# Six-phase forward pass: Mamba, feed-forward, attention and gated linear recurrence

A Trainium2 kernel in Tile, and a series of changes to it. Each change is traced through the code, then its result is given.

The kernel runs T = 256 tokens of width 1024 through six phases, keeping the residual `x` in SBUF. Weights stream in chunks through `load_chunk`; `split` turns each piece into a high part `wh` and a remainder `wl`, and the matmuls accumulate high and low products in one-bank PSUM tiles from `ps()`. Every group of weight matmuls ends in `step`, which runs the delayed callbacks in `q`, splits further pieces, issues modulation work through `ada` and pops a unit from `bg`. `pipe` fills `bg` with software-pipelined stages, the deepest stage first within a unit unless `first` names another. Data hazards and slot reuse are ordered by the framework's semaphores, and ScalarE table loads are kept in place by the manual edges that `table` and `act` add.

## The inputs

The reference program's inputs, by name, type and shape:

~~~text
x: float32 [1, 256, 1024]
ssm_ln_g: float32 [1, 1024]
ssm_in_w: float32 [1, 1024, 5152]
ssm_conv_w: float32 [1, 4, 3072]
ssm_conv_b: float32 [1, 3072]
ssm_dt_bias: float32 [1, 32]
ssm_a_log: float32 [1, 32]
ssm_d: float32 [1, 32]
ssm_norm_g: float32 [1, 2048]
ssm_out_w: float32 [1, 2048, 1024]
kv_ln_g: float32 [1024]
kv_w: float32 [1024, 2048]
k_norm_g: float32 [64]
rel_bias: float32 [32, 8]
attn_ln_g: float32 [1, 1024]
q_w: float32 [1, 1024, 1024]
q_norm_g: float32 [1, 64]
lam_vecs: float32 [1, 4, 64]
subln_g: float32 [1, 128]
attn_out_w: float32 [1, 1024, 1024]
ffn_ln_g: float32 [2, 1024]
ffn_up_w: float32 [2, 1024, 5632]
ffn_conv_w: float32 [2, 3, 5632]
ffn_conv_b: float32 [2, 5632]
ffn_down_w: float32 [2, 2816, 1024]
c_2: float32 [1, 1024]
w_ada_2: float32 [1, 1024, 6144]
b_ada_2: float32 [1, 6144]
g_mix_2: float32 [1, 1024]
w_in_2: float32 [1, 1024, 5448]
b_in_2: float32 [1, 5448]
rel_bias_2: float32 [32, 8]
conv_rnn_w_2: float32 [1, 4, 1024]
conv_rnn_b_2: float32 [1, 1024]
w_rg_2: float32 [1, 8, 128, 128]
b_rg_2: float32 [1, 1024]
w_ig_2: float32 [1, 8, 128, 128]
b_ig_2: float32 [1, 1024]
lru_lambda_2: float32 [1, 1024]
w_o_attn_2: float32 [1, 512, 1024]
w_o_rnn_2: float32 [1, 1024, 1024]
w_out_2: float32 [1, 1024, 1024]
g_ffn_2: float32 [1, 1024]
w_up_2: float32 [1, 1024, 5632]
conv_ffn_w_2: float32 [1, 3, 5632]
conv_ffn_b_2: float32 [1, 5632]
w_down_2: float32 [1, 2816, 1024]
g_final_2: float32 [1024]
~~~

## The kernel

This version passes the check below. Parts that the changes do not touch are left out, as marked.

~~~python
import math
from collections import deque
from contextlib import ExitStack
import numpy as np
import concourse.bass as bass
import concourse.tile as tile
from concourse import mybir
F32 = mybir.dt.float32
F32R = mybir.dt.float32r
AF = mybir.ActivationFunctionType
ALU = mybir.AluOpType
AX = mybir.AxisListType
PSUM = bass.MemoryType.PSUM
DRAM = bass.MemoryType.DRAM
D, T, KT = 1024, 256, 8
DI, HM, GM = 2048, 32, 4
FF, NF = 2816, 22
EPS = 1e-6
LAM_INIT = 0.8 - 0.6 * math.exp(-0.3)
NEG = -1e30
PHASES = ("mamba", "ffn0", "attn", "ffn1", "dsa", "ffn2")
CHUNK = 2048
QK = 2
SQ = 2
BH = 2
SOLO = 3
PARJ = 6
NP = 2
POOLED = {"ffn": (1, 3, 5, 7, 9, 11), "mamba": (1, 3, 5)}
DEFER = {"mamba": 2, "ffn": 8}
YP_ = 4
ND = 0
ZB = 10
GDV = ()
NAB = 3
BSP = 1
ADL = 8
LEADS = {"dsa": [3] * 6, "ffn": [4,3,3,2,2,2,2,3,3,3,4,4,4,4]}
O5 = 2
NRAW = 4
ADA_RATE = (0.3, 0.8, 1.0)
ADA_ORDER = list(range(8, 16)) + list(range(8)) + list(range(16, 48))
ATTN_ORDER = [("k", 0), ("q", 0), ("k", 1), ("q", 1), ("v", 0), ("v", 1), ("k", 2), ("q", 2),
              ("k", 3), ("q", 3), ("v", 2), ("v", 3)]
def _rows(k0, n):
    return [[(128 * k, 128 * k + 128)] for k in range(k0, k0 + n)]
def _plan(phases):
    P = []
    def b8(src, c0, w=128):
        P.append((src, _rows(0, 8), [(c0, c0 + w)]))
    def down(src, nk):
        for m in range(8):
            k = 0
            while k < nk:
                n = min(8, nk - k)
                P.append((src, _rows(k, n), [(128 * m, 128 * m + 128)]))
                k += n
    def ffn(up, dn):
        for j in range(NF):
            b8(up, 128 * j)
            b8(up, FF + 128 * j)
        down(dn, NF)
    def forma(src, c0, n):
        for c in range(n):
            for h in range(2):
                P.append((src, _rows(4 * h, 4), [(c0 + 256 * c, c0 + 256 * c + 256)]))
# ... lines 67 to 120 left out
_PC = {}
_PN = [0]
# ... lines 123 to 125 left out
    def add(n, w):
        _PC[n] = (_PN[0], w)
        _PN[0] += w
# ... lines 129 to 139 left out
NPAR = _PN[0]
C_ID, C_U, C_SL, C_OH = 0, 128, 256, 384
NCON = 384 + 256
# ... lines 143 to 157 left out
class Net:
    NS = 5
    RB = 4
    def __init__(self, ctx, tc, a, phases, dbg=None):
# ... lines 162 to 169 left out
        P = lambda n, b, **k: ctx.enter_context(tc.tile_pool(name=n, bufs=b, **k))
# ... lines 171 to 179 left out
        self.par = self.cp.tile([128, NPAR], F32, name="par")
        self.con = self.cp.tile([128, NCON], F32, name="con")
        self.x = self.cp.tile([128, 8, T], F32, name="x")
        self.half = self.cp.tile([128, 8], F32, name="half")
# ... lines 184 to 188 left out
        self.onec = self.cp.tile([128, 1], F32, name="onec")
        nc.vector.memset(self.onec, 1.0)
        e = _PC["kv_ln_g"][0]
        nc.scalar.dma_start(self.par[:, 0:e], a["par"][:, 0:e])
        xv = a["xT"].rearrange("p (k t) -> p k t", k=8)
        for h in range(4):
            nc.sync.dma_start(self.x[:, 2 * h:2 * h + 2, :], xv[:, 2 * h:2 * h + 2, :])
        self.ident = self.con[:, C_ID:C_ID + 128]
        self.ones = self.onec
        self.raw, self.spl = {}, {}
        self.ns, self.nu = 0, 0
        self.bg = deque()
        self.q = []
        self.sched = {}
        self.adaq, self.rate = None, 0
        self.now = 0
        for j in range(min(self.RB, len(self.chunks))):
            self.load_chunk(j)
            if j == 0:
                nc.sync.dma_start(self.con[:, 0:C_OH], a["con"][:, 0:C_OH])
        self.raws = []
    def load_chunk(self, j):
        c = self.chunks[j]
        w = self.a["w"]
        t = self.rawp.tile([128, CHUNK], F32, name="raw")
        self.nc.sync.dma_start(t[:, :c["n"]], bass.AP(tensor=w.tensor, offset=w.offset + 128 * c["off"],
                                                      ap=[[c["n"], 128], [1, c["n"]]]))
        self.raw[j] = t
        if j == min(PARJ, len(self.chunks) - 1):
            e = _PC["kv_ln_g"][0]
            self.nc.sync.dma_start(self.par[:, e:], self.a["par"][:, e:])
            self.nc.sync.dma_start(self.con[:, C_OH:], self.a["con"][:, C_OH:])
    def split(self, pool=False):
        i = self.ns
        if i >= len(self.pieces):
            return
        self.ns += 1
        nc = self.nc
        j, off = self.where[i]
        n = self.pieces[i][3] * self.pieces[i][4]
        src = self.raw[j][:, off:off + n]
        wh = self.whp.tile([128, 1024], F32R, name="wh")
        wl = self.wlp.tile([128, 1024], F32R, name="wl")
        nc.scalar.activation(wh[:, :n], src, AF.Copy)
        if pool:
            nc.gpsimd.tensor_tensor(wl[:, :n], src, wh[:, :n].bitcast(F32), op=ALU.subtract)
        else:
            self.pace = nc.vector.tensor_tensor(wl[:, :n], src, wh[:, :n].bitcast(F32), op=ALU.subtract)
        self.spl[i] = (wh, wl)
        if i == self.chunks[j]["p"][-1][0]:
            del self.raw[j]
            if j + self.RB < len(self.chunks):
                self.load_chunk(j + self.RB)
    def piece(self, src):
        i = self.nu
        while self.ns <= i:
            self.split()
        self.nu += 1
        assert self.pieces[i][0] == src, (self.pieces[i], src)
        return self.spl.pop(i)
    def table(self, name):
        if name == self.tname:
            return
        self.tname = name
        p = self.nc.scalar.preload_act_table_set(name)
        for i in self.tuse:
            self.after(p, i)
        self.tload, self.tuse = p, [p]
    def after(self, later, earlier):
        self.tc.add_manual_dep(later.ins, earlier.ins.name,
                               mybir.DependencyInfo(mybir.DependencyClass.NoSync, mybir.DependencyReason.DATA),
                               reason="order of the tables")
    def act(self, out, in_, func, **k):
        i = self.nc.scalar.activation(out, in_, func, **k)
        self.after(i, self.tload)
        self.tuse.append(i)
        return i
    def rsqrt(self, out, in_, n):
        nc = self.nc
        nc.vector.tensor_scalar(out, in_, 1.0 / n, EPS, op0=ALU.mult, op1=ALU.add)
        nc.gpsimd.tensor_tensor(out, out, self.half[:, 0:out.shape[1]], op=ALU.pow)
    def later(self, n, fn):
        self.q.append([n, fn])
    def step(self, bg=1):
        self.q, q = [], self.q
        for n, fn in q:
            if n <= 1:
                fn()
            else:
                self.q.append([n - 1, fn])
        for fn in self.sched.pop(self.now, ()):
            fn()
        self.now += 1
        self.since += 1
        lead = LEADS.get(self.part_of, ())
        lead = lead[self.since - 1] if self.since <= len(lead) else self.NS
        for _ in range(2):
            if self.ns < self.nu + lead:
                self.split(self.since in POOLED.get(self.part_of, ()))
        if self.adaq:
            self.ada(self.rate)
        for _ in range(bg):
            if self.bg:
                self.bg.popleft()()
    def at(self, n, fn):
        assert n >= self.now
        self.sched.setdefault(n, []).append(fn)
    def rest(self):
        for n in sorted(self.sched):
            for fn in self.sched.pop(n):
                fn()
    def flush(self):
        while self.q:
            self.q, q = [], self.q
            for n, fn in q:
                if n <= 1:
                    fn()
                else:
                    self.q.append([n - 1, fn])
    def drain(self):
        while self.bg:
            self.bg.popleft()()
    def pipe(self, n, stages, first=None):
        order = list(range(len(stages)))[::-1]
        if first is not None:
            order.remove(first)
            order.insert(0, first)
        for t in range(n + len(stages) - 1):
            todo = [(stages[s], t - s) for s in order if 0 <= t - s < n]
            def unit(todo=todo):
                for fn, i in todo:
                    fn(i)
            self.bg.append(unit)
    def ps(self):
        return self.mm.tile([128, 512], F32, name="mm")
    def ax(self):
        return self.axp.tile([128, 512], F32, name="ax")
    def P(self, n, i=0, w=1):
        o, _ = _PC[n]
        return self.par[:, o + i:o + i + w]
    def mmB(self, out, src, kx, xh, xl, first, last, m=128):
        wh, wl = self.piece(src)
        n = len(kx)
# ... lines 332 to 337 left out
    def raw_tile(self):
        return self.xp.tile([128, 2, 8, T + 2], F32R, name="rw")
    def shift_cols(self, rw, sh):
        nc = self.nc
        nc.vector.memset(rw[:, :, :, T:T + 2].bitcast(F32), 0.0)
        nc.scalar.activation(rw[:, 0, :, T], sh, AF.Copy)
        nc.vector.tensor_tensor(rw[:, 1, :, T], sh, rw[:, 0, :, T].bitcast(F32), op=ALU.subtract)
    def mkraw(self, k):
        nc = self.nc
        for h, l, g in self.raws:
            nc.scalar.activation(h[:, k, 0:T], self.x[:, k, :], AF.Copy, scale=g(k))
            nc.vector.scalar_tensor_tensor(l[:, k, 0:T], self.x[:, k, :], g(k), h[:, k, 0:T].bitcast(F32),
                                           op0=ALU.mult, op1=ALU.subtract)
    def tileR(self, src, rw, shift, post, m=128, bg=1):
# ... lines 352 to 358 left out
        def f():
            u = self.tp.tile([128, T], F32, name="ru", bufs=3)[0:m, :]
            nc.vector.tensor_tensor(u, pt[:, 0:T], self.rsb[0:m, :], op=ALU.mult)
            if shift:
                c = self.tp.tile([128, 1], F32, name="rc", bufs=3)[0:m, :]
                nc.scalar.activation(c, pt[:, T:T + 1], AF.Copy)
                nc.scalar.activation(u, u, AF.Identity, bias=c)
            post(u)
        self.later(1, f)
        self.step(bg)
    def tileB(self, src, nk, xh, xl, post, m=128, bg=1, delay=1):
        pt = self.ps()[0:m, 0:T]
        k = 0
        while k < nk:
            n = min(8, nk - k)
            self.mmB(pt, src, range(k, k + n), xh, xl, k == 0, k + n == nk, m)
            k += n
            if k >= nk:
                self.later(delay, lambda: post(pt))
            self.step(bg)
    def square(self, k, last=False):
        nc = self.nc
        if k == 0:
            self.acc = self.tp.tile([128, T], F32, name="sqacc", bufs=1)
            nc.scalar.activation(self.acc, self.x[:, 0, :], AF.Square)
            return
        s = self.tp.tile([128, T], F32, name="sq")
        nc.scalar.activation(s, self.x[:, k, :], AF.Square)
        if k == 7:
            self.sq7 = s
        else:
            nc.gpsimd.tensor_tensor(self.acc, self.acc, s, op=ALU.add)
    def rstd_bc(self, parts, n, bcast=True):
        nc = self.nc
        st = self.ax()
        for i, p in enumerate(parts):
            for tt in range(2):
                nc.tensor.matmul(st[:, tt:tt + 1], p[:, tt * 128:tt * 128 + 128], self.ones,
                                 start=(i == 0 and tt == 0), stop=i == len(parts) - 1, skip_group_check=True)
        rs = self.tp.tile([128, 2], F32, name="rs")
        self.rsqrt(rs, st[:, 0:2], n)
        self.rs = rs
        if not bcast:
            return None
        bc = self.ax()
        for tt in range(2):
            nc.tensor.matmul(bc[:, tt * 128:tt * 128 + 128], rs[:, tt:tt + 1].to_broadcast([128, 128]),
                             self.ident, start=True, stop=True)
        return bc[:, 0:T]
    def split_act(self, y, h, l):
        self.nc.scalar.activation(h, y, AF.Copy)
        self.nc.vector.tensor_tensor(l, y, h.bitcast(F32), op=ALU.subtract)
    def xn(self, i=0):
        h = self.xp.tile([128, 8, T], F32R, name=f"xh{i}")
        l = self.xp.tile([128, 8, T], F32R, name=f"xl{i}")
        return h, l
    def norm(self, g, shift=None):
        nc = self.nc
        h, l = self.xn()
        def start():
            bc = self.rstd_bc([self.acc, self.sq7], D)
            self.rsb = self.tp.tile([128, T], F32, name="rsb", bufs=1)
# ... lines 421 to 426 left out
        def part(k):
            y = self.tp.tile([128, T], F32, name="ny")
# ... lines 429 to 439 left out
        return h, l
    def add_x(self, m, pt, scale=None):
        nc = self.nc
        if scale is None:
            nc.vector.tensor_tensor(self.x[:, m, :], pt, self.x[:, m, :], op=ALU.add)
        else:
            nc.vector.scalar_tensor_tensor(self.x[:, m, :], pt, scale, self.x[:, m, :], op0=ALU.mult, op1=ALU.add)
        self.square(m)
        self.mkraw(m)
    def start_dsa(self):
        nc, P = self.nc, self.P
        la = self.la = self.cp.tile([128, 4, 8], F32, name="la")
# ... lines 452 to 461 left out
    def ada_start(self, pool):
        nc = self.nc
        self.adap = pool
        self.mod = self.cp.tile([128, 48], F32, name="mod")
        self.part = self.cp.tile([128, 2, 48], F32, name="mod_parts")
        self.sc = pool.tile([128, D], F32, name="silu_c", bufs=1)
        c = self.a["c"]
        nc.sync.dma_start(self.sc, bass.AP(tensor=c.tensor, offset=c.offset, ap=[[0, 128], [1, D]]))
        self.act(self.sc, self.sc, AF.Silu)
        self.adaq = deque((m, h) for m in ADA_ORDER for h in range(2))
        self.due = 0.0
    def ada(self, n):
        nc, w = self.nc, self.a["wada"]
        self.due += n
        while self.adaq and self.due >= 1:
            self.due -= 1
            m, h = self.adaq.popleft()
            t = self.adap.tile([128, D // 2], F32, name="ada")
            nc.sync.dma_start(t, bass.AP(tensor=w.tensor, offset=w.offset + (2 * m + h) * 65536,
                                         ap=[[D // 2, 128], [1, D // 2]]))
            i = nc.vector.scalar_tensor_tensor(t, t, 1.0, self.sc[:, h * 512:h * 512 + 512], op0=ALU.mult, op1=ALU.mult,
                                               accum_out=self.part[:, h, m:m + 1])
            self.after(i, self.pace)
            if h == 1:
                nc.vector.scalar_tensor_tensor(self.mod[:, m:m + 1], self.part[:, 0, m:m + 1], self.part[:, 1, m:m + 1],
                                               self.P("b_ada_2", m), op0=ALU.add, op1=ALU.add)
    def out(self, name, ap):
        if name in self.dbg:
            self.nc.gpsimd.dma_start(self.dbg[name], ap)
    def mamba(self, pool, nxt):
        nc = self.nc
        P, ident = self.P, self.ident
        U = self.con[:, C_U:C_U + 128]
        SL = self.con[:, C_SL:C_SL + 128]
# ... lines 496 to 498 left out
        tl = lambda n, s, b=1, d=F32: pool.tile(s, d, name=n, bufs=b)
        dt = tl("dt", [128, 2, 32])
        acs = tl("acs", [128, 3, 32])
        scr = self.dr.tile([32, 256], F32, name="acs_scr")
        BC = tl("BC", [128, 8, T])
        CB = tl("CB", [128, 4, 3, 128])
# ... lines 505 to 543 left out
        def conv_post(ct, dest, cb=None):
            def post(pt):
                cv = self.tp.tile([128, T], F32, name="cv", bufs=3)
                w = lambda k: P("ssm_conv_w", k * 24 + ct)
                nc.scalar.activation(cv, pt, AF.Identity, scale=w(3), bias=P("ssm_conv_b", ct))
                for d in range(1, 4):
                    nc.vector.scalar_tensor_tensor(cv[:, d:], pt[:, :T - d], w(3 - d), cv[:, d:],
                                                   op0=ALU.mult, op1=ALU.add)
                def act():
                    self.act(dest, cv, AF.Silu)
                    if cb is not None:
                        self.later(1, cb)
                self.later(1, act)
# ... lines 557 to 573 left out
        xs = self.xp.tile([128, 16, T], F32, name="rw")
# ... lines 575 to 579 left out
        E, M, XD, ABC, YP = {}, {}, {}, {}, {}
        yh01 = tl("yh01", [128, 8, T], d=F32R)
        yl01 = tl("yl01", [128, 8, T], d=F32R)
        late = {}
        def yt(t):
            if t < 8:
                return yh01[:, t, :], yl01[:, t, :]
            if not late:
                late["h"], late["l"] = self.xn()
            return late["h"][:, t - 8, :], late["l"][:, t - 8, :]
        def s0(t):
            a = tl("abc", [128, 2, T], 3)
            nc.scalar.dma_start(a, bass.AP(tensor=scr.tensor, offset=scr.offset + 512 * t,
                                           ap=[[0, 128], [256, 2], [1, 256]]))
            ABC[t] = a
        def s1(t):
            a = ABC.pop(t)
            e = tl("E", [128, 2, 3, 128], 2)
            for h in range(2):
                H = 2 * t + h
# ... lines 600 to 609 left out
            E[t] = (e, p)
        def s2(t):
            e, p = E.pop(t)
            xd = tl("xd", [128, 2, 2, 64], 3)
# ... lines 614 to 618 left out
            for h in range(2):
                nc.vector.tensor_tensor(mv[:, h, 0:3:2], e[:, h, 0:3:2, :], CB[:, t // 4, 0:3:2, :], op=ALU.mult)
            nc.gpsimd.tensor_tensor(mv[:, :, 1], e[:, :, 1, :], CB[:, t // 4, 1:2, :].to_broadcast([128, 2, 128]),
                                    op=ALU.mult)
            M[t], XD[t] = m, xd
        def s3(t):
            m, xd = M.pop(t), XD.pop(t)
            p = self.ax()
            for h in range(2):
                o = p[64 * h:64 * h + 64, :]
                nc.tensor.matmul(o[:, 0:128], xd[:, 0, h, :], m[:, h, 0:128], start=True, stop=True)
                nc.tensor.matmul(o[:, 128:256], xd[:, 0, h, :], m[:, h, 128:256], start=True, stop=False)
                nc.tensor.matmul(o[:, 128:256], xd[:, 1, h, :], m[:, h, 256:384], start=False, stop=True)
            YP[t] = p
        def s4(t):
            p = YP.pop(t)
            nc.vector.scalar_tensor_tensor(xs[:, t, :], xs[:, t, :], P("ssm_d", t), p[:, 0:256],
                                           op0=ALU.mult, op1=ALU.add)
        def zpost(t):
            def post(pt):
                z[t] = tl("z", [128, T], ZB)
                self.act(z[t], pt, AF.Tanh, scale=0.5)
                nc.vector.scalar_tensor_tensor(z[t], z[t], 1.0, pt, op0=ALU.add, op1=ALU.mult)
            return post
        def s5(t):
            e = nc.vector if t % 4 in GDV else nc.gpsimd
            e.tensor_tensor(xs[:, t, :], xs[:, t, :], z[t], op=ALU.mult)
            nc.scalar.activation(z[t], xs[:, t, :], AF.Square)
        def s6(t):
            if t % 4 < 3:
                return
            bc = self.rstd_bc([z.pop(i) for i in range(t - 3, t + 1)], 2048)
            for i in range(t - 3, t + 1):
                h, l = yt(i)
                nc.vector.scalar_tensor_tensor(xs[:, i, :], xs[:, i, :], hg[:, i:i + 1], bc, op0=ALU.mult, op1=ALU.mult)
                nc.scalar.activation(h, xs[:, i, :], AF.Copy)
                (nc.gpsimd if i % 4 < YP_ else nc.vector).tensor_tensor(l, xs[:, i, :], h.bitcast(F32), op=ALU.subtract)
        self.table("exp_and_others")
        hg = tl("hg", [128, 16])
        nc.vector.tensor_scalar(hg, P("ssm_norm_g", 0, 16), 0.5, None, op0=ALU.mult)
        self.pipe(16, [s0, s1, s2, s3, s4, s5, s6])
        for t in range(16):
            self.tileB("ssm_in_w", 8, xh, xl, zpost(t))
        yH = lambda k: yt(k)[0]
        yL = lambda k: yt(k)[1]
        pts = [self.tileB_f("ssm_out_w", 0, 8, 16, yH, yL) for m in range(NAB)]
        self.flush()
        self.drain()
        self.out("y", xs)
        nxt()
        for m in range(8):
            post = lambda pt, m=m: self.add_x(m, pt)
            if m < NAB:
                self.tileB_f("ssm_out_w", 8, 16, 16, yH, yL, post, pts[m])
            else:
                self.tileB_f("ssm_out_w", 0, 16, 16, yH, yL, post)
        self.flush()
    def tileB_f(self, src, k, end, nk, fh, fl, post=None, pt=None, bg=1):
        nc = self.nc
        if pt is None:
            pt = self.ps()[0:128, 0:T]
        while k < end:
            n = min(8, nk - k)
            wh, wl = self.piece(src)
            for a in range(n):
                h, l = wh[:, a * 128:a * 128 + 128], wl[:, a * 128:a * 128 + 128]
                nc.tensor.matmul(pt, h, fh(k + a), start=k + a == 0, stop=False)
                nc.tensor.matmul(pt, h, fl(k + a), start=False, stop=False)
                nc.tensor.matmul(pt, l, fh(k + a), start=False, stop=k + a == nk - 1)
            k += n
            if k >= nk:
                self.later(1, lambda: post(pt))
            self.step(bg)
        return pt
    def ffn(self, pool, up, down, gs, cw, cb, gate_first, nxt, shift=None, scale=None):
        nc, P = self.nc, self.P
        rw = self.rw
        self.table("silu_and_others")
        self.rate = ADA_RATE[0]
        self.since, self.part_of = 0, "ffn"
        xh, xl = self.norm(gs, shift=shift)
        hh = pool.tile([128, NF, T], F32R, name="hh", bufs=1)
        hl = pool.tile([128, NF, T], F32R, name="hl", bufs=1)
        cv = {}
        def conv(j, half):
            ct = j + NF * half
            def post(pt):
                w = lambda k: P(cw, k * 44 + ct)
                c = pool.tile([128, T], F32, name=f"cv{half}", bufs=3)
                nc.scalar.activation(c, pt, AF.Identity, scale=w(2), bias=P(cb, ct))
                for d in (1, 2):
                    nc.vector.scalar_tensor_tensor(c[:, d:], pt[:, :T - d], w(2 - d), c[:, d:],
                                                   op0=ALU.mult, op1=ALU.add)
                cv[j, half] = c
                if half == 1:
                    self.later(1, lambda: comb(j))
            return post
        def comb(j):
            g, u = (cv.pop((j, 0)), cv.pop((j, 1))) if gate_first else (cv.pop((j, 1)), cv.pop((j, 0)))
            self.last = self.act(g, g, AF.Silu)
            nc.vector.tensor_tensor(u, g, u, op=ALU.mult)
            self.later(1, lambda: self.split_act(u, hh[:, j, :], hl[:, j, :]))
        for j in range(NF):
            for half in range(2):
                if 2 * j + half < NRAW:
                    self.tileR(up, rw, shift is not None, conv(j, half))
                else:
                    self.tileB(up, 8, xh, xl, conv(j, half))
        self.flush()
        self.rate = ADA_RATE[1]
        nxt()
        for m in range(8):
            self.tileB(down, NF, hh, hl, lambda pt, m=m: self.add_x(m, pt, scale and scale(m)))
        self.flush()
    def bias_scr(self, name):
        nc = self.nc
        scr = self.dr.tile([8, 128, 384], F32, name=name + "_scr")
        row = self.dr.tile([8, 384], F32, name=name + "_row")
        def rows():
            p = self.ax()
            nc.tensor.matmul(p[0:8, 0:256], self.P(name, 0, 8)[0:32, :], self.con[0:32, C_OH:C_OH + 256],
                             start=True, stop=True)
            r = self.tp.tile([8, 384], F32, name="rev")
            nc.gpsimd.memset(r[:, 256:384], NEG)
            nc.scalar.activation(r[:, 0:256], p[0:8, 0:256], AF.Copy, scale=8.0)
            nc.gpsimd.dma_start(row, r)
        def copies(h):
            nc.gpsimd.dma_start(scr[h:h + BH].rearrange("h p c -> p h c"),
                                bass.AP(tensor=row.tensor, offset=row.offset + 384 * h, ap=[[0, 128], [384, BH], [1, 384]]))
        return scr, [rows] + [lambda h=h: copies(h) for h in range(0, 8, BH)]
    def bias_load(self, t, scr, h0, nh):
        nc = self.nc
        o = scr.offset + h0 * 128 * 384 + 127
        hs = 128 * 384
        nc.scalar.dma_start(t[:, :, 0:128], bass.AP(tensor=scr.tensor, offset=o + 128, ap=[[383, 128], [hs, nh], [1, 128]]))
        nc.scalar.dma_start(t[:, :, 128:384], bass.AP(tensor=scr.tensor, offset=o, ap=[[383, 128], [hs, nh], [1, 256]]))
    def attn(self, pool, nxt):
        nc, P, ident = self.nc, self.P, self.ident
        tl = lambda n, s, b=1, d=F32: pool.tile(s, d, name=n, bufs=b)
        self.table("exp_and_others")
        self.rate = ADA_RATE[2]
        self.since, self.part_of = 0, "attn"
        scr, units = self.scr1
        self.drain()
        lam2 = tl("lam2", [128, 2, 64])
# ... lines 764 to 796 left out
        def v_post(w, c, pt):
            for tt in range(2):
                nc.scalar.activation(v[:, tt, c * 256:c * 256 + 256], pt[:, tt * 256:tt * 256 + 256], AF.Copy,
                                     scale=rs[:, tt:tt + 1])
        def qk_post(w, c, pt):
            u = tl("u" + w, [128, 2, 4, 64], 2)
            for tt in range(2):
                nc.scalar.activation(u[:, tt].rearrange("p h d -> p (h d)"), pt[:, tt * 256:tt * 256 + 256], AF.Copy,
                                     scale=rs[:, tt:tt + 1])
            sq = tl("usq", [128, 2, 4, 64], 1)
            nc.scalar.activation(sq.rearrange("p a h d -> p (a h d)"), u.rearrange("p a h d -> p (a h d)"), AF.Square)
            ss = tl("uss", [128, 8], 2)
            nc.vector.tensor_reduce(ss, sq.rearrange("p a h d -> p (a h) d"), axis=AX.X, op=ALU.add)
            self.rsqrt(ss, ss, 64)
            self.later(QK, lambda: qk_post2(w, c, u, ss))
        def qk_post2(w, c, u, ss):
            uf = u.rearrange("p a h d -> p (a h) d")
            nc.vector.tensor_tensor(uf, uf, ss.rearrange("p (h o) -> p h o", o=1).to_broadcast([128, 8, 64]), op=ALU.mult)
            p = self.ax()
            for h in range(2):
                for tt in range(2):
                    nc.tensor.transpose(p[:, h * 256 + tt * 128:h * 256 + tt * 128 + 128],
                                        u[:, tt, 2 * h:2 * h + 2, :].rearrange("p h d -> p (h d)"), ident)
            t = tl("T" + w, [128, 2, T], 2)
            nc.scalar.activation(t.rearrange("p h t -> p (h t)"), p, AF.Copy, scale=P("k_norm_g" if w == "k" else "q_norm_g"))
            tT[w, c] = t
        S, L, AT, TT_, OS = {}, {}, {}, {}, {}
        oh, ol = tl("oh", [128, 8, T], d=F32R), tl("ol", [128, 8, T], d=F32R)
        BI = {}
        def a0(h):
            S[h] = []
            BI[h] = tl("bias", [128, 1, 384], 3)
            self.bias_load(BI[h], scr, h, 1)
            for c in range(2):
                p = self.ax()
# ... lines 832 to 859 left out
        def a3(h):
            l = AT.pop(h)
            p = self.ax()
            for b in range(3):
                nc.tensor.transpose(p[:, b * 128:b * 128 + 128], l[:, 0, b * 128:b * 128 + 128], ident)
            at = tl("at", [128, 384], 5)
            nc.scalar.activation(at, p[:, 0:384], AF.Copy)
            TT_[h] = at
# ... lines 868 to 880 left out
        def a5(h):
# ... lines 882 to 887 left out
            y = self.tp.tile([128, T], F32, name="ny")
# ... lines 889 to 915 left out
    def dsa(self, pool, nxt):
        nc, P, ident = self.nc, self.P, self.ident
        tl = lambda n, s, b=1, d=F32: pool.tile(s, d, name=n, bufs=b)
# ... lines 919 to 925 left out
        W = "w_in_2"
# ... lines 927 to 933 left out
        wi = tl("wi", [128, 2, 8])
        def biased(dest, bi, then=None):
            def post(pt):
                nc.scalar.activation(dest, pt, AF.Identity, bias=P("b_in_2", bi)[0:dest.shape[0], :])
                if then:
                    self.later(1, then)
            return post
        def v_tr():
            p = self.ax()
            for tt in range(2):
                nc.tensor.transpose(p[:, tt * 128:tt * 128 + 128], vT[:, tt * 128:tt * 128 + 128], ident)
            nc.scalar.activation(vt.rearrange("p a d -> p (a d)"), p[:, 0:256], AF.Copy)
        def ki_dup():
            nc.gpsimd.dma_start(kid[64:128, :], kw[0:64, :])
            p = self.ax()
            for tt in range(2):
                nc.tensor.transpose(p[:, tt * 8:tt * 8 + 8], kw[64:72, tt * 128:tt * 128 + 128], ident[64:72, 64:72])
            nc.vector.tensor_scalar(wi.rearrange("p a h -> p (a h)"), p[:, 0:16], 8 ** -0.5, None, op0=ALU.mult)
# ... lines 952 to 959 left out
        R = {}
        NC_ = -1e38
        DEAD = -3e38
# ... lines 963 to 980 left out
        def c2():
            nc.gpsimd.affine_select(sco[:, 0:128], sco[:, 0:128], [[-1, 128]], ALU.is_ge, NC_, base=0, channel_multiplier=1)
            nc.gpsimd.affine_select(sco[:, 128:384], sco[:, 128:384], [[-1, 256]], ALU.is_ge, NC_, base=128,
                                    channel_multiplier=1)
        def c3():
            m8 = [tl(f"m8{qt}", [128, 8], 2) for qt in range(2)]
            r = ((0, 128), (128, 384))
            for qt, (b, e) in enumerate(r):
                nc.vector.max(m8[qt], sco[:, b:e])
            for qt, (b, e) in enumerate(r):
                nc.vector.match_replace(sco[:, b:e], m8[qt], sco[:, b:e], DEAD)
        def c4():
            self.out("sel", sco)
            nc.vector.tensor_scalar(sco, sco, DEAD, NEG, op0=ALU.not_equal, op1=ALU.mult)
        heads = [t + 4 * s for t in range(4) for s in range(2)]
        S, L, TT_, BI = {}, {}, {}, {}
# ... lines 997 to 1038 left out
        OHL = []
# ... lines 1040 to 1052 left out
        gab = self.xp.tile([128, 16, T], F32, name="rw")
        ga, gb = gab[:, 0:8, :], gab[:, 8:16, :]
        yg = tl("yg", [128, 8, T])
        def xr_post(t):
            def post(pt):
                u = tl("xru", [128, T], 2)
                w = lambda k: P("conv_rnn_w_2", k * 8 + t)
                nc.scalar.activation(u, pt, AF.Identity, bias=P("b_in_2", 11 + t))
                nc.vector.tensor_scalar(xc[:, t, :], u, w(3), P("conv_rnn_b_2", t), op0=ALU.mult, op1=ALU.add)
                for d in range(1, 4):
                    nc.vector.scalar_tensor_tensor(xc[:, t, d:], u[:, :T - d], w(3 - d), xc[:, t, d:],
                                                   op0=ALU.mult, op1=ALU.add)
            return post
        def gates(t):
            wg = tl("wg", [128, 2, 128], 2)
            nc.gpsimd.dma_start(wg, self.a["wgates"][:, t * 256:t * 256 + 256].rearrange("p (a d) -> p a d", a=2))
            for a, (dst, bn) in enumerate(((rr, "b_rg_2"), (ii, "b_ig_2"))):
                p = self.ax()
                nc.tensor.matmul(p[:, 0:T], wg[:, a, :], xc[:, t, :], start=True, stop=True)
                self.act(dst[:, t, :], p[:, 0:T], AF.Sigmoid, bias=P(bn, t))
        def ga_post(t):
            def post(pt):
                self.act(ga[:, t, :], pt, AF.Sigmoid, bias=P("b_in_2", 27 + t))
                gates(t)
            return post
        bgb = tl("bgb", [128, 8])
        nc.vector.tensor_scalar(bgb, P("b_in_2", 35, 8), 0.5, None, op0=ALU.mult)
        def gb_post(t):
            return lambda pt: self.act(gb[:, t, :], pt, AF.Tanh, scale=0.5, bias=bgb[:, t:t + 1])
        def lru1(t):
            th = tl("th", [128, T], 2)
            nc.vector.tensor_scalar(rr[:, t, :], rr[:, t, :], nsp(t), None, op0=ALU.mult)
            self.act(th, rr[:, t, :], AF.Tanh, scale=-1.0)
            self.act(rr[:, t, :], rr[:, t, :], AF.Exp)
            nc.scalar.activation(yg[:, t, :], rr[:, t, :], AF.Square)
            nc.vector.scalar_tensor_tensor(yg[:, t, :], yg[:, t, :], 1.0, th, op0=ALU.add, op1=ALU.mult)
        def lru2():
            self.table("sqrt_and_others")
            for t in range(0, 8, SQ):
                y = yg[:, t:t + SQ, :].rearrange("p a t -> p (a t)")
                self.act(y, y, AF.Sqrt)
        def lru3(t):
            nc.vector.tensor_tensor(ii[:, t, :], ii[:, t, :], xc[:, t, :], op=ALU.mult)
            nc.vector.tensor_tensor(ii[:, t, :], ii[:, t, :], yg[:, t, :], op=ALU.mult)
            nc.vector.tensor_tensor_scan(xc[:, t, :], rr[:, t, :], ii[:, t, :], 0.0, op0=ALU.mult, op1=ALU.add)
        self.pipe(8, [c0, c1])
        self.bg.append(c2)
        for _ in range(8):
            self.bg.append(c3)
        self.bg.append(c4)
        self.bg.append(lambda: None)
        for t in range(8):
            self.tileB(W, 8, xh, xl, xr_post(t))
        self.table("sigmoid_and_others")
        for t in range(8):
            self.tileB(W, 8, xh, xl, ga_post(t))
        self.flush()
        self.table("exp_and_others")
        while len(self.bg) > 1:
            self.bg.popleft()()
        self.pipe(8, [a0, a1, a2, a3], first=1)
        for t in range(8):
            self.later(2 + t, lambda t=t: lru1(t))
        for t in range(8):
            self.tileB(W, 8, xh, xl, gb_post(t))
        self.flush()
        self.drain()
        self.out("o2", o_sb)
        lru2()
        self.bg.extend([lambda t=t: lru3(t) for t in range(8)])
        for t in range(4):
            self.later(1 + t, lambda t=t: a4(t))
        self.table("gelu_apprx_tanh_and_others")
        def yr_post(t):
            def post(pt):
                g = tl("th", [128, T], 2)
                self.act(g, pt, AF.Gelu_apprx_tanh, bias=P("b_in_2", 19 + t))
                nc.vector.tensor_tensor(yg[:, t, :], xc[:, t, :], g, op=ALU.mult)
            return post
        for t in range(8):
            self.tileB(W, 8, xh, xl, yr_post(t), delay=2)
        self.flush()
        self.out("rnn", yg)
# ... lines 1136 to 1138 left out
        for t in range(8):
            self.split_act(yg[:, t, :], rh[:, t, :], rl[:, t, :])
        mh = pool.tile([128, 8, T], F32R, name="rr", bufs=1)
        ml = pool.tile([128, 8, T], F32R, name="ii", bufs=1)
        for m in range(8):
            pa = self.ps()[:, 0:T]
            self.mmB(pa, "w_o_attn_2", range(4), OHL[0], OHL[1], True, True)
            self.step()
            pr = self.ps()[:, 0:T]
            self.mmB(pr, "w_o_rnn_2", range(8), rh, rl, True, True)
            def post(m=m, pa=pa, pr=pr):
                t1 = tl("mt1", [128, T], 2)
                nc.vector.tensor_tensor(t1, pa, ga[:, m, :], op=ALU.mult)
                t2 = tl("mt2", [128, T], 2)
                nc.vector.scalar_tensor_tensor(t2, gb[:, m, :], 1.0, pr, op0=ALU.add, op1=ALU.mult)
                nc.vector.scalar_tensor_tensor(t1, t2, 0.5, t1, op0=ALU.mult, op1=ALU.add)
                self.later(1, lambda: self.split_act(t1, mh[:, m, :], ml[:, m, :]))
            self.later(1, post)
            self.step()
        self.flush()
        nxt()
        for m in range(8):
            self.tileB("w_out_2", 8, mh, ml, lambda pt, m=m: self.add_x(m, pt, self.mod[:, 16 + m:17 + m]))
        self.flush()
    def final(self):
# ... lines 1164 to 1166 left out
        for k in range(8):
            dg = self.tp.tile([128, 128], F32, name="ny")
# ... lines 1169 to 1173 left out
        y = self.xp.tile([128, 2, D], F32, name="rw")
# ... lines 1175 to 1182 left out
    def run(self):
# ... lines 1184 to 1187 left out
        def nxt_of(name):
            def f():
                i = ph.index(name) + 1 if name else 0
                self.raws = []
                if i == len(ph):
                    return
                n = ph[i]
                rw = self.rw = self.raw_tile()
                if n in gains:
                    g = lambda k: P(gains[n], k)
                else:
                    a, gp = (8, "g_mix_2") if n == "dsa" else (32, "g_ffn_2")
                    gm = self.gm = self.cp.tile([128, 8], F32, name="gm" + n)
                    nc.vector.scalar_tensor_tensor(gm, self.mod[:, a:a + 8], 1.0, P(gp, 0, 8), op0=ALU.add, op1=ALU.mult)
                    self.shift_cols(rw, self.mod[:, a - 8:a])
                    g = lambda k: gm[:, k:k + 1]
                self.raws.append((rw[:, 0], rw[:, 1], g))
                if n == "attn":
                    self.rq = self.xn()
                    self.raws.append((*self.rq, lambda k: P("attn_ln_g", k)))
            return f
        self.mods = mods
        with ExitStack() as es:
# ... lines 1211 to 1217 left out
            if mods and not set(ph) & {"mamba", "ffn0", "attn", "ffn1"}:
                self.table("silu_and_others")
                self.ada_start(es.enter_context(tc.tile_pool(name="ada", bufs=2)))
                self.ada(100)
            nxt_of(None)()
            for k in range(8):
                self.mkraw(k)
                if k == 3:
                    self.split()
            self.split()
            self.split()
            for k in range(8):
                self.square(k)
            for _ in range(self.NS - 3):
                self.split()
            if "mamba" in ph and mods:
                self.start_dsa()
            if "mamba" in ph:
                with tc.tile_pool(name="mamba", bufs=1) as p:
                    self.mamba(p, nxt_of("mamba"))
            self.out("x1", self.x)
            if mods and self.adaq is None:
                ap = es.enter_context(tc.tile_pool(name="ada", bufs=2))
                self.bg.extend([lambda: None] * ADL + [lambda: self.ada_start(ap)])
            for n, s in (("attn", "scr1"), ("dsa", "scr2")):
                if n in ph:
                    for u in getattr(self, s)[1]:
                        self.bg.extend([u] + [lambda: None] * BSP)
            for name, out in (("ffn0", "x2"), ("attn", "x3"), ("ffn1", "x4")):
                if name in ph:
                    with tc.tile_pool(name=name, bufs=1) as p:
                        if name == "attn":
                            self.attn(p, nxt_of(name))
                        else:
                            l = name[-1]
                            self.ffn(p, "ffn_up_w" + l, "ffn_down_w" + l, lambda k: P("ffn_ln_g" + l, k),
                                     "ffn_conv_w" + l, "ffn_conv_b" + l, True, nxt_of(name))
                self.out(out, self.x)
            if mods:
                self.ada(len(self.adaq))
        if "dsa" in ph:
            with tc.tile_pool(name="dsa", bufs=1) as p:
                self.dsa(p, nxt_of("dsa"))
        self.out("x5", self.x)
        if "ffn2" in ph:
            with tc.tile_pool(name="ffn2", bufs=1) as p:
# ... lines 1264 to 1268 left out
def _col(v):
    return np.asarray(v).reshape(-1, 128).T
def _pack_params(i):
    t = np.zeros((128, NPAR), np.float32)
    def put(n, a, rows=128):
        o, w = _PC[n]
        t[:rows, o:o + w] = a
# ... lines 1276 to 1284 left out
    for n, s in (("k_norm_g", i["k_norm_g"]), ("q_norm_g", i["q_norm_g"][0])):
        put(n, np.tile(np.asarray(s), 2)[:, None])
# ... lines 1287 to 1314 left out
def _sources(i):
    g = lambda n: np.asarray(i[n])
    return {"ssm_in_w": g("ssm_in_w")[0], "ssm_out_w": g("ssm_out_w")[0], "kv_w": g("kv_w"), "q_w": g("q_w")[0],
            "attn_out_w": g("attn_out_w")[0], "ffn_up_w0": g("ffn_up_w")[0], "ffn_up_w1": g("ffn_up_w")[1],
            "ffn_down_w0": g("ffn_down_w")[0], "ffn_down_w1": g("ffn_down_w")[1], "w_in_2": g("w_in_2")[0],
            "w_o_attn_2": g("w_o_attn_2")[0], "w_o_rnn_2": g("w_o_rnn_2")[0], "w_out_2": g("w_out_2")[0],
            "w_up_2": g("w_up_2")[0], "w_down_2": g("w_down_2")[0]}
# ... lines 1322 to 1354 left out
def kernel(**inputs):
# ... lines 1356 to 1359 left out
    for n, a in host_arrays(inputs).items():
        arrays[f"in_{n}_dram"] = a
        args[n] = nc.dram_tensor(f"in_{n}_dram", a.shape, mybir.dt.from_np(a.dtype), kind="ExternalInput").ap()
    args["out"] = nc.dram_tensor("out_0_dram", (T, D), F32, kind="ExternalOutput").ap()
# ... lines 1364 to 1368 left out
~~~

## The check

Each version is built for the chip and then run in the instruction-level simulator with its race detector on. The run must end, and the outputs must be finite and agree with the reference within bounds. A version can fail by a data race (a PSUM bank conflict among them), a semaphore race, a deadlock, NaN or inf, wrong values, a read of memory that it has not written, or a refusal by the build. The simulator fills memory that was never written with NaN and refuses most reads of bytes that still belong to an earlier tile. Tile gives a tile its slot at its first write; tiles of one tag take their slots in the order in which the code first writes them, while other ready work may be reordered; a deadlock over slots is found when the kernel is built.

## Change 1, to the kernel above

~~~diff
--- before.py
+++ after.py
@@ -20,15 +20,16 @@
 NEG = -1e30
 PHASES = ("mamba", "ffn0", "attn", "ffn1", "dsa", "ffn2")
 CHUNK = 2048
-QK = 2
+QK = 3
+ZA = (1, 2)
 SQ = 2
 BH = 2
 SOLO = 3
 PARJ = 6
 NP = 2
-POOLED = {"ffn": (1, 3, 5, 7, 9, 11), "mamba": (1, 3, 5)}
+POOLED = {"ffn": (1, 3, 5, 7, 9, 11), "mamba": (1, 3, 5, *range(22, 44, 4))}
 DEFER = {"mamba": 2, "ffn": 8}
-YP_ = 4
+YP_ = 2
 ND = 0
 ZB = 10
 GDV = ()
@@ -38,7 +39,7 @@
 LEADS = {"dsa": [3] * 6, "ffn": [4,3,3,2,2,2,2,3,3,3,4,4,4,4]}
 O5 = 2
 NRAW = 4
-ADA_RATE = (0.3, 0.8, 1.0)
+ADA_RATE = (0.3, 1.0, 0.8)
 ADA_ORDER = list(range(8, 16)) + list(range(8)) + list(range(16, 48))
 ATTN_ORDER = [("k", 0), ("q", 0), ("k", 1), ("q", 1), ("v", 0), ("v", 1), ("k", 2), ("q", 2),
               ("k", 3), ("q", 3), ("v", 2), ("v", 3)]
@@ -398,8 +399,9 @@
         rs = self.tp.tile([128, 2], F32, name="rs")
         self.rsqrt(rs, st[:, 0:2], n)
         self.rs = rs
-        if not bcast:
-            return None
+        return self.bcast(rs) if bcast else None
+    def bcast(self, rs):
+        nc = self.nc
         bc = self.ax()
         for tt in range(2):
             nc.tensor.matmul(bc[:, tt * 128:tt * 128 + 128], rs[:, tt:tt + 1].to_broadcast([128, 128]),
@@ -640,14 +642,23 @@
                 self.act(z[t], pt, AF.Tanh, scale=0.5)
                 nc.vector.scalar_tensor_tensor(z[t], z[t], 1.0, pt, op0=ALU.add, op1=ALU.mult)
             return post
+        RS = {}
         def s5(t):
             e = nc.vector if t % 4 in GDV else nc.gpsimd
             e.tensor_tensor(xs[:, t, :], xs[:, t, :], z[t], op=ALU.mult)
             nc.scalar.activation(z[t], xs[:, t, :], AF.Square)
+            if t % 4 in ZA:
+                b = t - t % 4
+                nc.gpsimd.tensor_tensor(z[b], z[b], z[t], op=ALU.add)
         def s6(t):
             if t % 4 < 3:
                 return
-            bc = self.rstd_bc([z.pop(i) for i in range(t - 3, t + 1)], 2048)
+            self.rstd_bc([z[i] for i in range(t - 3, t + 1) if i % 4 not in ZA], 2048, bcast=False)
+            RS[t] = self.rs
+        def s7(t):
+            if t % 4 < 3:
+                return
+            bc = self.bcast(RS[t])
             for i in range(t - 3, t + 1):
                 h, l = yt(i)
                 nc.vector.scalar_tensor_tensor(xs[:, i, :], xs[:, i, :], hg[:, i:i + 1], bc, op0=ALU.mult, op1=ALU.mult)
@@ -656,7 +667,7 @@
         self.table("exp_and_others")
         hg = tl("hg", [128, 16])
         nc.vector.tensor_scalar(hg, P("ssm_norm_g", 0, 16), 0.5, None, op0=ALU.mult)
-        self.pipe(16, [s0, s1, s2, s3, s4, s5, s6])
+        self.pipe(16, [s0, s1, s2, s3, s4, s5, s6, s7])
         for t in range(16):
             self.tileB("ssm_in_w", 8, xh, xl, zpost(t))
         yH = lambda k: yt(k)[0]
@@ -811,7 +822,7 @@
             self.later(QK, lambda: qk_post2(w, c, u, ss))
         def qk_post2(w, c, u, ss):
             uf = u.rearrange("p a h d -> p (a h) d")
-            nc.vector.tensor_tensor(uf, uf, ss.rearrange("p (h o) -> p h o", o=1).to_broadcast([128, 8, 64]), op=ALU.mult)
+            nc.gpsimd.tensor_tensor(uf, uf, ss.rearrange("p (h o) -> p h o", o=1).to_broadcast([128, 8, 64]), op=ALU.mult)
             p = self.ax()
             for h in range(2):
                 for tt in range(2):
~~~

The change sums two of each four squared z tiles into z[b] on GpSimd, splits the gated norm into s6 and s7, moves the qk_post2 scaling to GpSimd and retunes constants such as QK. Two things are to be checked: whether the two slots of uss and u suffice with QK at 3, and whether rstd_bc counts every squared z tile of a group exactly once.

`uss` has two slots shared by k and q; `uk` and `uq` have two each. The last reader of `ss` is the multiply in `qk_post2`, and the last readers of `u` are the transposes after it. That multiply needs only its own `u` and `ss`, both written in `qk_post`, and `later` keeps the `qk_post2` calls in order. A third tile's first write therefore waits for work that never waits for it, whether `QK` is 2 or 3. Both operands are SBUF tiles, so GpSimd can reach them.

With `ZA = (1, 2)`, `s5(1)` and `s5(2)` add their squares into `z[0]` in units 6 and 7. `s6(3)`, in unit 9, passes `z[0]` and `z[3]`: three squares plus one, each counted once. The Trainium skill's page "PSUM — Partial Sum Buffer" says that a matmul without the first flag overwrites where the bit is clear, so the second column starts clean too. The divisor 2048 is 4 × 512, because `z` holds twice the gate. `s7(3)` reads `RS[3]` in unit 10, after `s6(3)` set it.

Verdict: it passes the check.

Result: the version passed the check.

## Change 2, on top of change 1

~~~diff
--- before.py
+++ after.py
@@ -647,9 +647,6 @@
             e = nc.vector if t % 4 in GDV else nc.gpsimd
             e.tensor_tensor(xs[:, t, :], xs[:, t, :], z[t], op=ALU.mult)
             nc.scalar.activation(z[t], xs[:, t, :], AF.Square)
-            if t % 4 in ZA:
-                b = t - t % 4
-                nc.gpsimd.tensor_tensor(z[b], z[b], z[t], op=ALU.add)
         def s6(t):
             if t % 4 < 3:
                 return
~~~

The change removes from s5 the GpSimd addition that folds the squared z tiles named in ZA into z[b], and leaves s6 and s7 as they are. Two things are to be checked: whether the tiles s6 passes to rstd_bc together hold the squares of all four tiles of a group, and whether each slot of z is freed before a later zpost needs it.

`s6` still calls `self.rstd_bc([z[i] for i in range(t - 3, t + 1) if i % 4 not in ZA], 2048, bcast=False)` with `ZA = (1, 2)`. For t = 3 the list is `z[0]` and `z[3]`. In the version it starts from, `z[0]` held the squares of tiles 0, 1 and 2. Now each tile holds only its own Square, and nothing reads the squares in `z[1]` and `z[2]`.

The sum covers 256 of the group's 512 channels, yet the divisor stays 2048, which is 4 × 512 for a doubled gate. With four equal tiles the mean is halved and `rs` comes out √2 too large. `s7` multiplies all four `xs` tiles by this `bc`, in each of the four groups, and the results go through `ssm_out_w` into `x`.

The tag `z` has `ZB = 10` slots for 16 tiles. `z[10]` needs one freed slot; even that of `z[0]` is last read by the matmuls in `s6(3)`, which read no `z` tile past `z[3]`. The slots come free, and the fault is the missing half of the sum.

Verdict: it gives wrong values.

Result: the version gave wrong values.

~~~text
output 0 (1, 256, 1024): relative error 1.011e+00 (under 2e-2 is asked for); farthest at (0, 27, 130): 46.29825210571289 for -27.627309799194336
~~~

## Change 3, to the kernel above

~~~diff
--- before.py
+++ after.py
@@ -1087,10 +1087,12 @@
             nc.scalar.activation(yg[:, t, :], rr[:, t, :], AF.Square)
             nc.vector.scalar_tensor_tensor(yg[:, t, :], yg[:, t, :], 1.0, th, op0=ALU.add, op1=ALU.mult)
         def lru2():
+            y = yg.rearrange("p a t -> p (a t)")
             self.table("sqrt_and_others")
-            for t in range(0, 8, SQ):
-                y = yg[:, t:t + SQ, :].rearrange("p a t -> p (a t)")
-                self.act(y, y, AF.Sqrt)
+            self.act(y, y, AF.Sqrt)
+            self.table("sigmoid_and_others")
+            g = gb.rearrange("p a t -> p (a t)")
+            self.act(g, g, AF.Sigmoid)
         def lru3(t):
             nc.vector.tensor_tensor(ii[:, t, :], ii[:, t, :], xc[:, t, :], op=ALU.mult)
             nc.vector.tensor_tensor(ii[:, t, :], ii[:, t, :], yg[:, t, :], op=ALU.mult)
@@ -1114,7 +1116,7 @@
         for t in range(8):
             self.later(2 + t, lambda t=t: lru1(t))
         for t in range(8):
-            self.tileB(W, 8, xh, xl, gb_post(t))
+            self.tileB(W, 8, xh, xl, biased(gb[:, t, :], 35 + t))
         self.flush()
         self.drain()
         self.out("o2", o_sb)
@@ -1150,8 +1152,8 @@
                 t1 = tl("mt1", [128, T], 2)
                 nc.vector.tensor_tensor(t1, pa, ga[:, m, :], op=ALU.mult)
                 t2 = tl("mt2", [128, T], 2)
-                nc.vector.scalar_tensor_tensor(t2, gb[:, m, :], 1.0, pr, op0=ALU.add, op1=ALU.mult)
-                nc.vector.scalar_tensor_tensor(t1, t2, 0.5, t1, op0=ALU.mult, op1=ALU.add)
+                nc.vector.tensor_tensor(t2, pr, gb[:, m, :], op=ALU.mult)
+                nc.vector.tensor_tensor(t1, t1, t2, op=ALU.add)
                 self.later(1, lambda: self.split_act(t1, mh[:, m, :], ml[:, m, :]))
             self.later(1, post)
             self.step()
@@ -1237,12 +1239,12 @@
                     self.mamba(p, nxt_of("mamba"))
             self.out("x1", self.x)
             if mods and self.adaq is None:
-                ap = es.enter_context(tc.tile_pool(name="ada", bufs=2))
-                self.bg.extend([lambda: None] * ADL + [lambda: self.ada_start(ap)])
-            for n, s in (("attn", "scr1"), ("dsa", "scr2")):
-                if n in ph:
-                    for u in getattr(self, s)[1]:
-                        self.bg.extend([u] + [lambda: None] * BSP)
+                self.table("silu_and_others")
+                self.ada_start(es.enter_context(tc.tile_pool(name="ada", bufs=2)))
+            if "attn" in ph:
+                self.bg.extend(self.scr1[1])
+            if "dsa" in ph:
+                self.bg.extend(self.scr2[1])
             for name, out in (("ffn0", "x2"), ("attn", "x3"), ("ffn1", "x4")):
                 if name in ph:
                     with tc.tile_pool(name=name, bufs=1) as p:
~~~

The change computes the gb gate as a Sigmoid in lru2 rather than a Tanh form, does one Sqrt over yg, calls ada_start directly after mamba and queues the bias units without spacing. Two things are to be checked: whether ada_start and the unspaced units get their slots and data in an order that can finish, and whether gb is complete before lru2 and used consistently in post.

`self.table("silu_and_others")` now stands before `ada_start`, so its Silu has its table, and the same call in `ffn` returns at once. Each `ada` tile, of two slots, is written by a DMA and consumed by one `scalar_tensor_tensor`, which needs that DMA, `self.sc` and `self.pace`, a split issued earlier. None of these needs a later `ada` tile. With `BH = 2` each scratch has five units, `rows` before four `copies`. Ten units at one per step fit into the 44 + 24 steps of `ffn0`, and `attn` calls `self.drain()` as well, so both scratches are written before any `bias_load`.

Each `biased(gb[:, t, :], 35 + t)` runs in the step of its own `tileB`, and `flush` runs the remaining `lru1` calls. All eight parts of `gb` and `yg` are therefore written before `lru2`. There the Sqrt and the Sigmoid each follow their own table load and cover 8 × 256 columns. The old form was (tanh(x/2) + 1) · 0.5, which equals sigmoid(x); `post` now multiplies `pr` by `gb` without the 1 and the 0.5.

Verdict: it passes the check.

Result: the version passed the check.

## Change 4, on top of change 3

~~~diff
--- before.py
+++ after.py
@@ -1239,12 +1239,12 @@
                     self.mamba(p, nxt_of("mamba"))
             self.out("x1", self.x)
             if mods and self.adaq is None:
-                self.table("silu_and_others")
-                self.ada_start(es.enter_context(tc.tile_pool(name="ada", bufs=2)))
-            if "attn" in ph:
-                self.bg.extend(self.scr1[1])
-            if "dsa" in ph:
-                self.bg.extend(self.scr2[1])
+                ap = es.enter_context(tc.tile_pool(name="ada", bufs=2))
+                self.bg.extend([lambda: None] * ADL + [lambda: self.ada_start(ap)])
+            for n, s in (("attn", "scr1"), ("dsa", "scr2")):
+                if n in ph:
+                    for u in getattr(self, s)[1]:
+                        self.bg.extend([u] + [lambda: None] * BSP)
             for name, out in (("ffn0", "x2"), ("attn", "x3"), ("ffn1", "x4")):
                 if name in ph:
                     with tc.tile_pool(name=name, bufs=1) as p:
~~~

The change puts ada_start back into the bg queue behind ADL empty units and spaces the bias units by BSP again, keeping the Sigmoid form of gb. Two things are to be checked: whether ada_start runs, and self.mod is filled, before anything needs adaq or reads mod, and whether the bias units have written scr1 and scr2 before bias_load reads them.

`mamba` empties `bg` with `self.drain()`, so the queue now starts with `ADL` = 8 empty units and then `ada_start`. One unit is popped per step, so `ada_start` runs in step 9 of `ffn0`, where `self.table("silu_and_others")` is already active for its Silu. Until then `if self.adaq:` sees None and skips.

`ADA_ORDER` puts columns 8 to 15 and 0 to 7 first, which is 32 half-column items. Steps 10 to 44 of `ffn0` at 0.3 and its 24 down steps at 0.8 give 29.7; the 44 up steps of `ffn1` add 13.2. That is above 32 before `nxt` in `ffn1` reads `self.mod[:, 0:16]`, without counting `attn`. `self.ada(len(self.adaq))` finishes the rest before `dsa`.

The bias units are five per scratch, each followed by `BSP` = 1 empty unit, so they add 20 entries. The queue holds 29, and `ffn0` has 44 + 24 = 68 steps. Within each list `rows` stands before the `copies`, and `attn` drains once more. Both scratches are written before any `bias_load` reads them.

Verdict: it passes the check.

Result: the version passed the check.

## Change 5, on top of change 1

~~~diff
--- before.py
+++ after.py
@@ -653,12 +653,7 @@
         def s6(t):
             if t % 4 < 3:
                 return
-            self.rstd_bc([z[i] for i in range(t - 3, t + 1) if i % 4 not in ZA], 2048, bcast=False)
-            RS[t] = self.rs
-        def s7(t):
-            if t % 4 < 3:
-                return
-            bc = self.bcast(RS[t])
+            bc = self.rstd_bc([z.pop(i) for i in range(t - 3, t + 1)], 2048)
             for i in range(t - 3, t + 1):
                 h, l = yt(i)
                 nc.vector.scalar_tensor_tensor(xs[:, i, :], xs[:, i, :], hg[:, i:i + 1], bc, op0=ALU.mult, op1=ALU.mult)
@@ -667,7 +662,7 @@
         self.table("exp_and_others")
         hg = tl("hg", [128, 16])
         nc.vector.tensor_scalar(hg, P("ssm_norm_g", 0, 16), 0.5, None, op0=ALU.mult)
-        self.pipe(16, [s0, s1, s2, s3, s4, s5, s6, s7])
+        self.pipe(16, [s0, s1, s2, s3, s4, s5, s6])
         for t in range(16):
             self.tileB("ssm_in_w", 8, xh, xl, zpost(t))
         yH = lambda k: yt(k)[0]
@@ -822,7 +817,7 @@
             self.later(QK, lambda: qk_post2(w, c, u, ss))
         def qk_post2(w, c, u, ss):
             uf = u.rearrange("p a h d -> p (a h) d")
-            nc.gpsimd.tensor_tensor(uf, uf, ss.rearrange("p (h o) -> p h o", o=1).to_broadcast([128, 8, 64]), op=ALU.mult)
+            nc.vector.tensor_tensor(uf, uf, ss.rearrange("p (h o) -> p h o", o=1).to_broadcast([128, 8, 64]), op=ALU.mult)
             p = self.ax()
             for h in range(2):
                 for tt in range(2):
~~~

The change merges s7 back into s6, which again passes all four z tiles of a group to rstd_bc, and returns the qk_post2 scaling to VectorE. Two things are to be checked: whether each squared tile enters the sum in rstd_bc exactly once, given what s5 does to z[b], and whether u and uss stay valid until qk_post2 reads them with QK at 3.

`ZA = (1, 2)` and the addition in `s5` stay: `nc.gpsimd.tensor_tensor(z[b], z[b], z[t], op=ALU.add)`. For the first group, `s5(1)` in unit 6 and `s5(2)` in unit 7 turn `z[0]` into q0 + q1 + q2, where q is a squared tile. `s6(3)`, in unit 9, now passes `z.pop(i)` for i from 0 to 3. `rstd_bc` sums these to q0 + 2·q1 + 2·q2 + q3.

Six tile counts are divided by 2048, the divisor for four tiles of a doubled gate. With equal tiles the mean is 1.5 times too large and `rs` shrinks by √(4/6), about 0.82. `s6` scales all four `xs` tiles of each group by it, and `ssm_out_w` carries the error into `x`.

In `qk_post2` the multiply, now on VectorE, reads only its own `u` and `ss`. A third `uss` or `u` tile waits for that call, and the call waits for no later tile of these tags, so `QK` = 3 leaves the data valid. The double count decides.

Verdict: it gives wrong values.

Result: the version gave wrong values.

~~~text
output 0 (1, 256, 1024): relative error 7.453e-01 (under 2e-2 is asked for); farthest at (0, 79, 16): -29.338396072387695 for 35.6284294128418
~~~

## Change 6, to the kernel above

~~~diff
--- before.py
+++ after.py
@@ -634,36 +634,55 @@
             p = YP.pop(t)
             nc.vector.scalar_tensor_tensor(xs[:, t, :], xs[:, t, :], P("ssm_d", t), p[:, 0:256],
                                            op0=ALU.mult, op1=ALU.add)
+        def gate(g):
+            def f():
+                zz = z[g]
+                zf = zz.rearrange("p a t -> p (a t)")
+                self.act(zf, zf, AF.Silu)
+                for i in range(4):
+                    t = 4 * g + i
+                    e = nc.vector if i % 2 else nc.gpsimd
+                    e.tensor_tensor(xs[:, t, :], xs[:, t, :], zz[:, i, :], op=ALU.mult)
+                    nc.scalar.activation(zz[:, i, :], xs[:, t, :], AF.Square)
+            return f
+        def rms(g):
+            def f():
+                zz = z.pop(g)
+                bc = self.rstd_bc([zz[:, i, :] for i in range(4)], 512)
+                for i in range(4):
+                    t = 4 * g + i
+                    h, l = yt(t)
+                    nc.vector.scalar_tensor_tensor(xs[:, t, :], xs[:, t, :], P("ssm_norm_g", t), bc,
+                                                   op0=ALU.mult, op1=ALU.mult)
+                    self.split_act(xs[:, t, :], h, l)
+            return f
         def zpost(t):
             def post(pt):
-                z[t] = tl("z", [128, T], ZB)
-                self.act(z[t], pt, AF.Tanh, scale=0.5)
-                nc.vector.scalar_tensor_tensor(z[t], z[t], 1.0, pt, op0=ALU.add, op1=ALU.mult)
+                if t % 4 == 0:
+                    z[t // 4] = tl("z", [128, 4, T], 3)
+                nc.scalar.activation(z[t // 4][:, t % 4, :], pt, AF.Copy)
             return post
-        def s5(t):
-            e = nc.vector if t % 4 in GDV else nc.gpsimd
-            e.tensor_tensor(xs[:, t, :], xs[:, t, :], z[t], op=ALU.mult)
-            nc.scalar.activation(z[t], xs[:, t, :], AF.Square)
-        def s6(t):
-            if t % 4 < 3:
-                return
-            bc = self.rstd_bc([z.pop(i) for i in range(t - 3, t + 1)], 2048)
-            for i in range(t - 3, t + 1):
-                h, l = yt(i)
-                nc.vector.scalar_tensor_tensor(xs[:, i, :], xs[:, i, :], hg[:, i:i + 1], bc, op0=ALU.mult, op1=ALU.mult)
-                nc.scalar.activation(h, xs[:, i, :], AF.Copy)
-                (nc.gpsimd if i % 4 < YP_ else nc.vector).tensor_tensor(l, xs[:, i, :], h.bitcast(F32), op=ALU.subtract)
         self.table("exp_and_others")
-        hg = tl("hg", [128, 16])
-        nc.vector.tensor_scalar(hg, P("ssm_norm_g", 0, 16), 0.5, None, op0=ALU.mult)
-        self.pipe(16, [s0, s1, s2, s3, s4, s5, s6])
+        self.pipe(16, [s0, s1, s2, s3, s4])
         for t in range(16):
+            if t == 12:
+                self.table("silu_and_others")
+                gate(0)()
+                gate(1)()
+                self.table("exp_and_others")
+            if t in (13, 15):
+                rms((t - 13) // 2)()
             self.tileB("ssm_in_w", 8, xh, xl, zpost(t))
         yH = lambda k: yt(k)[0]
         yL = lambda k: yt(k)[1]
         pts = [self.tileB_f("ssm_out_w", 0, 8, 16, yH, yL) for m in range(NAB)]
         self.flush()
         self.drain()
+        self.table("silu_and_others")
+        gate(2)()
+        gate(3)()
+        rms(2)()
+        rms(3)()
         self.out("y", xs)
         nxt()
         for m in range(8):
@@ -689,7 +708,6 @@
             if k >= nk:
                 self.later(1, lambda: post(pt))
             self.step(bg)
-        return pt
     def ffn(self, pool, up, down, gs, cw, cb, gate_first, nxt, shift=None, scale=None):
         nc, P = self.nc, self.P
         rw = self.rw
@@ -733,19 +751,15 @@
     def bias_scr(self, name):
         nc = self.nc
         scr = self.dr.tile([8, 128, 384], F32, name=name + "_scr")
-        row = self.dr.tile([8, 384], F32, name=name + "_row")
-        def rows():
-            p = self.ax()
-            nc.tensor.matmul(p[0:8, 0:256], self.P(name, 0, 8)[0:32, :], self.con[0:32, C_OH:C_OH + 256],
-                             start=True, stop=True)
-            r = self.tp.tile([8, 384], F32, name="rev")
+        def unit(h):
+            p = self.ax()
+            nc.tensor.matmul(p[:, 0:256], self.P(name, h)[0:32, :].to_broadcast([32, 128]),
+                             self.con[0:32, C_OH:C_OH + 256], start=True, stop=True)
+            r = self.tp.tile([128, 384], F32, name="rev")
             nc.gpsimd.memset(r[:, 256:384], NEG)
-            nc.scalar.activation(r[:, 0:256], p[0:8, 0:256], AF.Copy, scale=8.0)
-            nc.gpsimd.dma_start(row, r)
-        def copies(h):
-            nc.gpsimd.dma_start(scr[h:h + BH].rearrange("h p c -> p h c"),
-                                bass.AP(tensor=row.tensor, offset=row.offset + 384 * h, ap=[[0, 128], [384, BH], [1, 384]]))
-        return scr, [rows] + [lambda h=h: copies(h) for h in range(0, 8, BH)]
+            nc.scalar.activation(r[:, 0:256], p[:, 0:256], AF.Copy, scale=8.0)
+            nc.gpsimd.dma_start(scr[h], r)
+        return scr, [lambda h=h: unit(h) for h in range(8)]
     def bias_load(self, t, scr, h0, nh):
         nc = self.nc
         o = scr.offset + h0 * 128 * 384 + 127
~~~

The change gates mamba in groups of four with Silu through gate and rms, holds z in three four-tile slots, drops the return from tileB_f and builds bias_scr one head at a time. Two things are to be checked: whether the second tileB_f call for each m below NAB continues the accumulator begun in pts, and whether z's slots free up in time for zpost(12).

`pts` collects what `tileB_f` returns for `NAB` = 3 calls over k 0 to 7. With `return pt` gone, it holds three Nones. The later calls, `self.tileB_f("ssm_out_w", 8, 16, 16, yH, yL, post, pts[m])`, find `pt is None` and take a new tile from `self.ps()`. Their k + a runs from 8 to 15, so `start=k + a == 0` is false for all 24 matmuls.

Each `mm` tile fills one bank, and the 16 `ssm_in_w` tiles of the `zpost` loop alone outnumber the 8 banks, so an earlier tile held this bank and set the bits of columns 0 to 255. The Trainium skill's page "PSUM — Partial Sum Buffer" says that such a matmul adds where the bit is set. The first one therefore reads bytes that still belong to the earlier tile.

`z[3]`, first written by `zpost(12)`, needs the slot of `z[0]`, whose last reader is `rms(0)`, issued at t = 13. `rms(0)` reads nothing that `zpost(12)` writes, so it can be scheduled first and no circle forms there.

Verdict: it reads memory that it has not written, or goes out of bounds.

Result: the version read memory that it had not written, or went out of bounds.

~~~text
RuntimeError: Attempt to read data for psum tensor mm_2385 (id: 94) accessed memory that's potentially conflicting with
  - mm_2171 (line 323, 
~~~
